# Two mixer layers: feed-forward, long convolution, local, biased and cross attention

A Trainium2 kernel in raw Bass, and a series of changes to it. Each change is traced through the code, then its result is given.

Each engine runs its own queue through a `Fori` over two layers; activations stay in SBUF in `xT`, and weights arrive in units of 128 partitions through four `raw` buffers. For every unit the scalar engine writes the rounded part `wh`, the vector engine writes the remainder `wl`, and the PE forms three products per 128-row slice in a PSUM bank. The semaphores `high_ready`, `split_ready`, `unit_done` and `evac` count units, with offsets of `UNITS` = 184 per layer, and the four `landed` semaphores count 16 for each load of their buffer, so each wait names the unit whose buffer or bank it needs. In the cross-attention stage the memory is split into `memH` and `memL`; keys are formed with the weights stationary into `kX`, values with the memory stationary into `VX`, and `rsm` and `tmp[3]` carry the memory's normalisation. The gpsimd queue loads filter constants, bias strips and the memory once earlier stages have released the shared regions.

## The inputs

The reference program's inputs, by name, type and shape:

~~~text
x: float32 [1, 512, 1024]
mem: float32 [1, 256, 1024]
norm_g: float32 [2, 10, 1024]
w_in: float32 [2, 1024, 3072]
w_out: float32 [2, 1024, 1024]
na_rpb: float32 [2, 6, 15, 31]
t5_table: float32 [32, 6]
hy_conv_w: float32 [2, 3, 768]
hy_conv_b: float32 [2, 768]
hy_f_w1: float32 [2, 33, 64]
hy_f_b1: float32 [2, 64]
hy_f_w2: float32 [2, 64, 64]
hy_f_b2: float32 [2, 64]
hy_f_w3: float32 [2, 64, 64]
hy_f_b3: float32 [2, 64]
hy_f_w4: float32 [2, 64, 512]
hy_freq: float32 [2, 64]
hy_decay: float32 [2, 512]
hy_skip: float32 [2, 256]
xa_wq: float32 [2, 1024, 1024]
xa_wkv: float32 [2, 1024, 2048]
xa_wo: float32 [2, 1024, 1024]
ffn_w_in: float32 [2, 2, 1024, 5632]
ffn_w_out: float32 [2, 2, 2816, 1024]
~~~

## The kernel

This version passes the check below. Parts that the changes do not touch are left out, as marked.

~~~python
from contextlib import ExitStack
import math
import numpy as np
import concourse.bass as bass
from concourse import mybir
ALU = mybir.AluOpType
ACT = mybir.ActivationFunctionType
F32 = mybir.dt.float32
F32R = mybir.dt.float32r
AX = mybir.AxisListType
P = 128
LAYERS = 2
D = 1024
T = 512
DT = D // P
MEM = 256
MT = MEM // P
KVW = 512
FF = 2816
FT = FF // P
FH = FT // 2
EPS = 1e-6
ROWS, COLS = 8, 64
NA_H = 6
WC, WR = 16, 8
C_H = 6
HYT = 2
FW = 64
EMB = 33
BIG = 1e30
KEEP_BUSY = 3
LOG_EXP_SET = 6
STRIP = 7 * P
U_IN = (0, 124)
U_OUT = (44, 168)
U_HY, U_VA, U_VC, U_QA, U_KA, U_QC, U_KC = 60, 66, 69, 72, 75, 78, 81
U_WO, U_XQ, U_XK, U_XV, U_XO = 84, 92, 100, 108, 116
UNITS = 184
USED0, SPLIT0, EVAC0, X0 = 2, 4, 4, 1
IT_A, IT_C, IT_X, ITEMS = 0, 24, 48, 64
GR_A, GR_C, GR_X, GROUPS = 0, 4, 8, 16
TWO_PI_HI = 6.28125
TWO_PI_LO = 2 * math.pi - TWO_PI_HI
ROUND = 1.5 * 2.0 ** 23
PI_IN = 3.1415925
G0, CW0, CB0, SK0, NPAR = 0, 80, 98, 104, 106
PRE = (0, 2, 5, 8)
POST = (1, 4, 7, 9)
G_GROUP, G_MEM = 3, 6
NA_START = (0, 8, 24, 32)
NA_CHUNKS = (0, 8, 16, 24, 32, 40, 48)
def build(nc, x, mem, par, w_first, w_second, w_proj, rpb, t5, fw1, fw23, fw4, fvec, decay,
          k_emb, k_fwd, k_inv, k_time, k_namask, k_hot, k_lnn, k_eye, out):
    with ExitStack() as ctx:
        def sb(name, shape, dt=F32):
            return ctx.enter_context(nc.sbuf_tensor(name, shape, dt))
        def sem(name):
            return ctx.enter_context(nc.semaphore(name))
        bank = [ctx.enter_context(nc.psum_tensor(f"bank{i}", [P, 512], F32)) for i in range(8)]
# ... lines 60 to 77 left out
        def overlay(*sets):
            return [over(s) for s in sets]
        base = nc.sbuf_base if not callable(nc.sbuf_base) else nc.sbuf_base()
        def place(parts):
            made = {}
            with ExitStack() as st:
                for name, shape, dt in parts:
                    made[name] = st.enter_context(nc.sbuf_tensor(name, shape, dt))
            return made
# ... lines 87 to 95 left out
            ("w1", [P, FW], F32), ("w2", [P, FW], F32), ("w3", [P, FW], F32), ("w4", [P, 512], F32),
            ("fv", [P, 8], F32), ("tneg", [P, 4], F32)])
        at = place([
            ("qA", [P, 3, T], F32), ("kA", [P, 3, T], F32), ("vt", [P, 3, T], F32),
            ("VA", [P, 7, 384], F32), ("biasA", [P, 3, NA_H, 256], F32), ("qC", [P, 3, T], F32),
            ("kC", [P, 3, T], F32), ("VC", [P, 4, 384], F32), ("strip", [P, C_H, STRIP], F32)])
        ac = place([
            ("over_qA", [P, 3, T], F32), ("over_kA", [P, 3, T], F32), ("kCh", [P, 3, T], F32R),
            ("over_VA", [P, 7, 384], F32), ("qCh", [P, 3, T], F32R), ("over_biases", [P, 2, NA_H, 256], F32),
            ("qCl", [P, 3, T], F32R), ("kCl", [P, 3, T], F32R)])
        xa = place([
            ("memT", [P, DT, MEM], F32), ("memH", [P, DT, MEM], F32R), ("memL", [P, DT, MEM], F32R),
            ("qX", [P, DT, T], F32), ("kX", [P, DT, MEM], F32),
            ("VX", [P, MT, D], F32), ("yx", [P, DT, T], F32)])
        st = place([("hot", [P, 1024], F32), ("lnn", [P, 1024], F32),
                    ("t5s", [P, 8], F32)])
        strip = at["strip"]
        rstrip = strip[:].rearrange("p h n -> p (h n)")[:, 0:NA_H * 384].rearrange(
            "p (h r c) -> p h r c", h=NA_H, r=WR)
        amask = strip[:].rearrange("p h n -> p (h n)")[:, NA_H * 384:NA_H * 384 + 768].rearrange(
            "p (y n) -> p y n", y=3)
        scratch = nc.dram_tensor("bias_of_distance", (C_H, 1024), F32, kind="Internal").ap()
        region = ctx.enter_context(nc.sbuf_tensor("region", [P, 2 * FT * T], F32))
        assert region is not None
        on = sb("on", [P, T])
# ... lines 121 to 191 left out
        o_read = sem("o_read")
        g_sq = sem("g_sq")
        g_log = sem("g_log")
        hyrs = sem("hyrs")
        g_rs = sem("g_rs")
        o_ready = sem("o_ready")
        ot_mm = sem("ot_mm")
        oh_ready = sem("oh_ready")
        o_split = sem("o_split")
        mem_loaded = sem("mem_loaded")
        memh_ready = sem("memh_ready")
        mem_ready = sem("mem_ready")
        s_mact = sem("s_mact")
        s_msq = sem("s_msq")
        s_mmm = sem("s_mmm")
        mem_log = sem("mem_log")
        rsm_ready = sem("rsm_ready")
        s_t5 = sem("s_t5")
        s_t5b = sem("s_t5b")
        scratch_out = sem("scratch_out")
        stored = sem("stored")
        passed = sem("passed")
        def wait_apart(e, sem_, value):
            e.wait_ge(sem_, value).then_inc(passed, 1)
        def wait_unit(e, L, u):
            e.wait_ge(unit_done, L * UNITS + u + 1 + USED0)
        def high(e, L, u, k, it=0):
            e.wait_ge(landed[u % 4], (L * (UNITS // 4) + (u // 4 + 1) + it) * 16)
            e.wait_ge(unit_done, L * UNITS + 4 * it + (u - 1 + USED0))
            e.activation(wh[u % 2][:, 0:k * P], raw[u % 4][:, 0:k * P], ACT.Copy).then_inc(high_ready, 1)
        def low(e, L, u, k, it=0):
            e.wait_ge(high_ready, L * UNITS + 4 * it + (u + 1))
            e.tensor_tensor(wl[u % 2][:, 0:k * P], raw[u % 4][:, 0:k * P],
                            wh[u % 2][:, 0:k * P].bitcast(F32), ALU.subtract).then_inc(split_ready, 1)
        block = ctx.enter_context(nc.Block())
        @block.sync
        def _(e):
            def load(L, u, src, k, it=0):
                e.wait_ge(split_ready, L * UNITS + 4 * it + (u - 3 + SPLIT0))
                e.dma_start(raw[u % 4][:, 0:k * P], src).then_inc(landed[u % 4], 16)
            for k in range(DT):
                e.dma_start(xT[:, k, :], x[k]).then_inc(x_loaded, 16)
            with e.Fori(0, LAYERS) as L:
                def ffn(f):
                    with e.Fori(0, FT // 2) as it:
                        for j in range(4):
                            load(L, U_IN[f] + j, w_first[bass.ds(L * 88 + it * 4 + (f * 44 + j), 1)].rearrange(
                                "a p n -> (a p) n"), DT, it)
                    with e.Fori(0, 4) as it:
                        for j in range(4):
                            load(L, U_OUT[f] + j, w_second[bass.ds(L * 32 + it * 4 + (f * 16 + j), 1)].rearrange(
                                "a p n -> (a p) n"), FH, it)
                ffn(0)
                with e.Fori(0, 16) as it:
                    for j in range(4):
                        load(L, U_HY + j, w_proj[bass.ds(L * 64 + it * 4 + j, 1)].rearrange(
                            "a p n -> (a p) n"), DT, it)
                ffn(1)
            for k in range(DT):
                e.wait_ge(x_ready, LAYERS * 32 - 7 + k + X0)
                e.dma_start(out[k], xT[:, k, :]).then_inc(stored, 16)
            e.wait_ge(stored, 16 * DT)
        @block.tensor
        def _(e):
            def unit(L, u, k, rH, rL, it=0, dest=None, first=True, last=True, n=T, k0=0):
                b = bank[u % 4 if dest is None else dest]
                e.wait_ge(split_ready, L * UNITS + 4 * it + (u + 1 + SPLIT0))
                if first:
                    e.wait_ge(evac, L * UNITS + 4 * it + (u - 3 + EVAC0))
                for kk in range(k):
                    cut = slice(kk * P, kk * P + P)
                    e.matmul(b[:, 0:n], wh[u % 2][:, cut], rH(k0 + kk), start=first and kk == 0, stop=False)
                    e.matmul(b[:, 0:n], wh[u % 2][:, cut], rL(k0 + kk), start=False, stop=False)
                    mm = e.matmul(b[:, 0:n], wl[u % 2][:, cut], rH(k0 + kk), start=False,
                                  stop=last and kk == k - 1)
                mm.then_inc(unit_done, 1)
            def memory_values(L, j):
                u, block, part = U_XV + j, j // 4, j % 4
                e.wait_ge(split_ready, L * UNITS + (u + 1 + SPLIT0))
                if part == 0:
                    e.wait_ge(evac, L * UNITS + (u - (4 if block else 2) + EVAC0))
                for m in range(MT):
                    b = bank[2 * block + m]
                    for kk in range(2):
                        k = 2 * part + kk
                        hi, lo = (xa[n][:, k, m * P:m * P + P] for n in ("memH", "memL"))
                        cut = slice(kk * KVW, kk * KVW + KVW)
                        e.matmul(b[:], hi, wh[u % 2][:, cut], start=k == 0, stop=False)
                        e.matmul(b[:], hi, wl[u % 2][:, cut], start=False, stop=False)
                        mm = e.matmul(b[:], lo, wh[u % 2][:, cut], start=False, stop=k == DT - 1)
                mm.then_inc(unit_done, 1)
            def u_of(k):
                return uH[:, k, :]
            def ul_of(k):
                return uL[:, k, :]
            def first_units(L, u, a):
                for n in range(2):
                    e.wait_ge(split_ready, L * UNITS + (u + n + 1 + SPLIT0))
                    e.wait_ge(evac, L * UNITS + (u + n - 3 + EVAC0))
                for k in range(DT):
                    e.wait_ge(u_ready, L * 32 + (a * 8 + k + 1))
                    cut = slice(k * P, k * P + P)
                    for n in range(2):
                        b, w = bank[(u + n) % 4], (u + n) % 2
                        e.matmul(b[:], wh[w][:, cut], uH[:, k, :], start=k == 0, stop=False)
                        e.matmul(b[:], wh[w][:, cut], uL[:, k, :], start=False, stop=False)
                        mm = e.matmul(b[:], wl[w][:, cut], uH[:, k, :], start=False, stop=k == DT - 1)
                        if k == DT - 1:
                            mm.then_inc(unit_done, 1)
            def presum_mm(L, a):
                e.wait_ge(preacc, L * 32 + (a * 8 + DT))
                e.matmul(bank[6][:], ones[:], tmp[3][:], start=True, stop=True).then_inc(presum, 1)
            def postsum_mm(L, a):
                e.wait_ge(postacc, L * 32 + (a * 8 + DT))
                e.matmul(bank[7][:], ones[:], tmp[0][:], start=True, stop=True).then_inc(postsum, 1)
            def ffn(L, f):
                first_units(L, U_IN[f], 3 * f)
                unit(L, U_IN[f] + 2, DT, u_of, ul_of)
                presum_mm(L, 3 * f)
# ... lines 311 to 320 left out
            def attention(L, part, steps):
# ... lines 322 to 324 left out
                def ih(t):
                    return (t // 6 % 4, t % 6) if t < IT_X else ((t - IT_X) // 4, t % 4)
                for s in steps:
                    if s < n:
                        t = first + s
                        kind, (i, h) = kind_of(t), ih(t)
                        if part == "mixer" and s < 2:
                            e.wait_ge(evac, L * UNITS + (U_KC + s + EVAC0))
                        if kind == "C" and s == IT_C:
                            e.wait_ge(c_split, L * 6 + 6)
                        if s >= 2:
                            e.wait_ge(prob_ready, L * ITEMS + (t - 1))
                        S = bank[t % 2]
# ... lines 338 to 341 left out
                        else:
# ... lines 343 to 349 left out
                            else:
# ... lines 351 to 353 left out
                                mm = e.matmul(S[:], ql[lo:lo + 64, j, cut], kh[lo:lo + 64, j, :],
                                              start=False, stop=True)
                        mm.then_inc(score_mm, 1)
                    if part == "mixer" and 2 <= s < 7:
                        for _ in range(KEEP_BUSY):
# ... lines 359 to 372 left out
                    if 0 <= s3 < n:
# ... lines 374 to 382 left out
                        O = bank[4 + g % 2]
# ... lines 384 to 412 left out
            with e.Fori(0, LAYERS) as L:
# ... lines 414 to 442 left out
                for part in range(2):
                    for half in range(2):
                        for kt in (2 * half, 2 * half + 1):
                            for m in range(4):
                                rhs = hy["even"][:, m, :] if part == 0 else hy["taps"][:, m, 256:512]
                                mm = e.matmul(bank[4 + 2 * part + half][:, kt % 2 * 256:kt % 2 * 256 + 256],
                                              hy["fwd"][:, part, m, kt * P:kt * P + P], rhs,
                                              start=m == 0, stop=m == 3)
                        mm.then_inc(filt_mm, 1)
                e.wait_ge(filt_ready, L * 4 + 4)
                for part in range(2):
                    for half in range(2):
                        for kt in (2 * half, 2 * half + 1):
                            for m in range(4):
                                mm = e.matmul(bank[6 - 2 * part + half][:, kt % 2 * 256:kt % 2 * 256 + 256],
                                              hy["fwd"][:, part, m, kt * P:kt * P + P], hy["zt"][:, m, :],
                                              start=m == 0, stop=m == 3)
                        mm.then_inc(z_mm, 1)
                e.wait_ge(prod, L * 12 + 12)
                e.wait_ge(inv_loaded, L * 16 + 16)
                for c in range(HYT):
                    for part in range(2):
                        for kt in range(4):
                            mm = e.matmul(bank[4 + c][:], hy["taps"][:, kt, part * 256 + c * P:part * 256 + c * P + P],
                                          hy["inv"][:, part, kt, :], start=part + kt == 0, stop=part == 1 and kt == 3)
                    mm.then_inc(y_mm, 1)
                for c in range(HYT):
                    e.wait_ge(hysq, L * 2 + c + 1)
                    mm = e.matmul(bank[6][:], ones[:], tmp[4 + c][:], start=c == 0, stop=c == 1)
                mm.then_inc(hysum, 1)
                def turn_values(j):
                    e.wait_ge(evac, L * UNITS + (U_VA + j + 1 + EVAC0))
                    vt = at["vt"][:, j % 3, :]
                    if j < 3:
                        for half in range(2):
                            if j >= 1:
                                e.wait_ge(vt_out, L * 9 + 2 * j - 1 + half)
                            for n, c in enumerate(NA_CHUNKS[4 * half:4 * half + 4]):
                                mm = e.transpose(bank[4 + half][:, n * P:n * P + P], vt[:, c * ROWS:c * ROWS + P], eye[:])
                            mm.then_inc(vt_mm, 1)
                    else:
                        b = (4, 5, 4)[j - 3]
                        e.wait_ge(vt_out, L * 9 + (5, 6, 7)[j - 3])
                        for n in range(4):
                            mm = e.transpose(bank[b][:, n * P:n * P + P], vt[:, n * P:n * P + P], eye[:])
                        mm.then_inc(vt_mm, 1)
                for j in range(18):
                    unit(L, U_VA + j, DT, u_of, ul_of)
# ... lines 491 to 497 left out
                e.wait_ge(o_split, L * 32 + 24)
                for j in range(8):
                    unit(L, U_WO + j, DT, u_of, ul_of)
                postsum_mm(L, 1)
                first_units(L, U_XQ, 2)
                for j in range(2, 8):
                    unit(L, U_XQ + j, DT, u_of, ul_of)
                    if j == 2:
                        presum_mm(L, 2)
                    if j == 4:
                        e.wait_ge(s_msq, L * 16 + 16)
                        for m in range(MT):
                            e.matmul(bank[7][:, m:m + 1], tmp[2][:, m * P:m * P + P], ones[:, 0:1],
                                     start=True, stop=True)
                        e.matmul(bank[7][:, MEM:2 * MEM], ones[:], tmp[2][:, 0:MEM],
                                 start=True, stop=True).then_inc(s_mmm, 1)
                e.wait_ge(mem_ready, L * 8 + 8)
                for j in range(8):
                    unit(L, U_XK + j, DT, lambda k: xa["memH"][:, k, :], lambda k: xa["memL"][:, k, :], n=MEM)
                for j in range(8):
                    memory_values(L, j)
                e.wait_ge(evac, L * UNITS + (U_XO + EVAC0))
                attention(L, "cross", range(22))
                e.wait_ge(o_split, L * 32 + 32)
                for j in range(8):
                    unit(L, U_XO + j, DT, u_of, ul_of)
                postsum_mm(L, 2)
                ffn(L, 1)
        @block.scalar
        def _(e):
            def load_log_exp():
                e.add_instruction(mybir.InstLoadActFuncSet(act_func_set_id=LOG_EXP_SET, ins=[], outs=[],
                                                           name=nc.get_next_instruction_name()))
            def prenorm(L, a, u):
                for k in range(DT):
                    e.wait_ge(x_ready, L * 32 + ((a * 8 - 7 + k if a else 0) + X0))
                    e.activation(uH[:, k, :], xT[:, k, :], ACT.Copy,
                                 scale=pr[:, G0 + PRE[a] * 8 + k:G0 + PRE[a] * 8 + k + 1]).then_inc(uh_ready, 1)
                for k in range(DT):
                    if k >= 2:
                        e.wait_ge(preacc, L * 32 + (a * 8 + k - 1))
                    e.activation(tmp[4 + k % 2][:], xT[:, k, :], ACT.Square).then_inc(presq, 1)
                    if k == 1:
                        high(e, L, u + 2, DT)
                high(e, L, u + 3, DT)
            def pre_rs(L, a):
                e.wait_ge(presum, L * 4 + (a + 1))
                e.activation(rs[:], bank[6][:], ACT.Ln, scale=1.0 / D, bias=epsc[:, 0:1]).then_inc(prelog, 1)
                e.wait_ge(prelog, L * 4 + (a + 1))
                e.activation(rs[:], rs[:], ACT.Exp, scale=-0.5).then_inc(rs_ready, 1)
            def post_rs(L, a):
                half = a in (0, 3)
                e.wait_ge(postsum, L * 4 + (a + 1))
                e.activation(rsp[:], bank[7][:], ACT.Ln, scale=(4.0 if half else 1.0) / D,
                             bias=epsc[:, 1:2] if half else epsc[:, 0:1]).then_inc(postlog, 1)
                e.wait_ge(postlog, L * 4 + (a + 1))
                e.activation(rsp[:], rsp[:], ACT.Exp, scale=-0.5).then_inc(rsp_ready, 1)
            def y_tile(L, a, j, src, dst, inc, it=None):
                k = j if it is None else 2 * it + j
                if it is None and j >= 2:
                    e.wait_ge(postacc, L * 32 + (a * 8 + j - 1))
                e.activation(tmp[4 + j % 2][:], src[:], ACT.Square).then_inc(postsq, 1)
                e.activation(dst, src[:], ACT.Copy).then_inc(evac, inc)
            def ffn(L, f):
                a = 3 * f
# ... lines 563 to 568 left out
                def pair(q, it, ahead):
                    p = L * 44 + 2 * it + (f * 22 + q)
                    if ahead:
                        high(e, L, U_IN[f] + 2 * q + 2, DT, it)
                    e.wait_ge(gate_scaled, p + 1)
                    e.activation(tmp[q][:], tmp[q][:], ACT.Silu).then_inc(silu_ready, 1)
                    if ahead:
                        high(e, L, U_IN[f] + 2 * q + 3, DT, it)
                    e.wait_ge(hid_ready, p + 1)
                    e.activation(hH[:, bass.ds((2 * it + q) * T, T)], tmp[2 + q][:], ACT.Copy).then_inc(hidh_ready, 1)
                pair(0, 0, False)
                pair(1, 0, True)
# ... lines 581 to 589 left out
                def tile(q, it, ahead):
                    u = U_OUT[f] + 2 * q
                    if ahead:
                        high(e, L, u + 2, FH, it)
                        high(e, L, u + 3, FH, it)
                    else:
                        e.wait_ge(unit_done, L * UNITS + 4 * it + (u + 2 + USED0))
                    e.wait_ge(postacc, L * 32 + 2 * it + (a * 8 + q - 1)) if not (isinstance(it, int) and it == 0) else None
                    e.activation(tmp[4 + q][:], bank[2 * q][:], ACT.Square).then_inc(postsq, 1)
                    e.activation(yf[:, bass.ds(2 * it + q, 1), :].rearrange("p a n -> p (a n)"), bank[2 * q][:],
                                 ACT.Copy).then_inc(evac, 2)
# ... lines 601 to 673 left out
            with e.Fori(0, LAYERS) as L:
# ... lines 675 to 679 left out
                for j in range(2, 6):
# ... lines 681 to 688 left out
                    else:
# ... lines 690 to 693 left out
                        for m in range(4):
                            if m >= 2:
                                e.wait_ge(taps_ready, L * 7 + m - 1)
                            e.activation(tmp[1 + m % 2][:], tmp[0][:], ACT.Exp,
                                         scale=hy["tneg"][:, m:m + 1]).then_inc(window, 1)
                for n in range(2):
                    e.wait_ge(zt_mm, L * 2 + n + 1)
                    e.activation(hy["zt"][:, 2 * n:2 * n + 2, :], bank[4 + n][:].rearrange("p (k c) -> p k c", k=2),
                                 ACT.Copy).then_inc(zt_ready, 1)
                for n in range(4):
                    e.wait_ge(filt_mm, L * 4 + n + 1)
                    e.activation(hy["filt"][:, n // 2, n % 2 * 2:n % 2 * 2 + 2, :],
                                 bank[4 + n][:].rearrange("p (k c) -> p k c", k=2), ACT.Copy).then_inc(filt_ready, 1)
                for c in range(HYT):
                    e.wait_ge(hyout, L * 6 + 2 * c + 2)
                    e.activation(tmp[4 + c][:], yb[c][:], ACT.Square).then_inc(hysq, 1)
                e.wait_ge(hysum, L + 1)
                e.activation(rsp[:], bank[6][:], ACT.Ln, scale=1.0 / (HYT * P), bias=epsc[:, 0:1]).then_inc(hylog, 1)
                e.wait_ge(hylog, L + 1)
                e.activation(rsp[:], rsp[:], ACT.Exp, scale=-0.5).then_inc(hyrs, 1)
                for j in range(18):
                    if j < 16:
                        high(e, L, U_VA + j + 2, DT)
                    if 1 <= j <= 3:
                        for half in range(2):
                            e.wait_ge(vt_mm, L * 9 + 2 * (j - 1) + half + 1)
                            w = 4 - half
                            e.activation(at["VA"][:, 4 * half:4 * half + w, (j - 1) * P:j * P],
                                         bank[4 + half][:, 0:w * P].rearrange("p (n c) -> p n c", n=w),
                                         ACT.Copy).then_inc(vt_out, 1)
                    elif 4 <= j <= 6:
                        e.wait_ge(vt_mm, L * 9 + j + 3)
                        e.activation(at["VC"][:, :, (j - 4) * P:(j - 3) * P],
                                     bank[(4, 5, 4)[j - 4]][:].rearrange("p (n c) -> p n c", n=4),
                                     ACT.Copy).then_inc(vt_out, 1)
                    if j in (15, 16):
                        attention(L, "mixer", [j - 15])
                attention(L, "mixer", range(2, 55))
                def out_tiles(base, a):
                    for j in range(8):
                        if j < 6:
                            high(e, L, base + j + 2, DT)
                        else:
                            wait_unit(e, L, base + j)
                        y_tile(L, a, j, bank[(base + j) % 4], xa["yx"][:, j, :], 1)
                    post_rs(L, a)
# ... lines 740 to 744 left out
                for j in range(24):
# ... lines 746 to 749 left out
                    if j < 8:
                        e.activation(xa["memH"][:, j, :], xa["memT"][:, j, :], ACT.Copy,
                                     scale=pr[:, G0 + G_MEM * 8 + j:G0 + G_MEM * 8 + j + 1]).then_inc(memh_ready, 1)
                    if j < 4:
                        if j >= 2:
                            e.wait_ge(s_msq, L * 16 + 4 * j - 4)
                        e.activation(tmp[4 + j % 2][:].rearrange("p (k m) -> p k m", k=2),
                                     xa["memT"][:, 2 * j:2 * j + 2, :], ACT.Square).then_inc(s_mact, 1)
                    if j == 5:
                        e.wait_ge(s_mmm, L + 1)
                        e.activation(rsm[:], bank[7][:, 0:MT], ACT.Ln, scale=1.0 / D,
                                     bias=epsc[:, 0:1]).then_inc(mem_log, 1)
                        e.activation(tmp[3][:, 0:MEM], bank[7][:, MEM:2 * MEM], ACT.Ln, scale=1.0 / D,
                                     bias=epsc[:, 0:1]).then_inc(mem_log, 1)
                        e.wait_ge(mem_log, L * 2 + 2)
                        e.activation(rsm[:], rsm[:], ACT.Exp, scale=-0.5).then_inc(rsm_ready, 1)
                        e.activation(tmp[3][:, 0:MEM], tmp[3][:, 0:MEM], ACT.Exp, scale=-0.5).then_inc(rsm_ready, 1)
                high(e, L, U_XO, DT)
                high(e, L, U_XO + 1, DT)
                attention(L, "cross", range(22))
                out_tiles(U_XO, 2)
                high(e, L, U_IN[1], DT)
                high(e, L, U_IN[1] + 1, DT)
                prenorm(L, 3, U_IN[1])
                ffn(L, 1)
        @block.vector
        def _(e):
            def update(L, a, k, y):
                t = tmp[1 + k % 2]
                e.scalar_tensor_tensor(t[:], y[:, k, :], pr[:, G0 + POST[a] * 8 + k:G0 + POST[a] * 8 + k + 1],
                                       rsp[:], ALU.mult, ALU.mult).then_inc(y_scaled, 1)
                e.wait_ge(y_scaled, L * 32 + (a * 8 + k + 1))
                e.tensor_tensor(xT[:, k, :], xT[:, k, :], t[:], ALU.add).then_inc(x_ready, 1)
            def low_u(L, a, k):
                e.wait_ge(uh_ready, L * 32 + (a * 8 + k + 1))
                e.scalar_tensor_tensor(uL[:, k, :], xT[:, k, :], pr[:, G0 + PRE[a] * 8 + k:G0 + PRE[a] * 8 + k + 1],
                                       uH[:, k, :].bitcast(F32), ALU.mult, ALU.subtract).then_inc(u_ready, 1)
            def post_rs(L, a):
                e.wait_ge(rsp_ready, L * 4 + (a + 1))
            def pre_rs(L, a):
                wait_apart(e, rs_ready, L * 4 + (a + 1))
            def add_pre(L, a, u):
                for k in range(DT):
                    n = L * 32 + (a * 8 + k)
                    e.wait_ge(presq, n + 1)
                    if k == 0:
                        e.tensor_copy(tmp[3][:], tmp[4][:]).then_inc(preacc, 1)
                    else:
                        e.wait_ge(preacc, n)
                        e.tensor_tensor(tmp[3][:], tmp[3][:], tmp[4 + k % 2][:], ALU.add).then_inc(preacc, 1)
                    if k == 1:
                        low(e, L, u + 2, DT)
                low(e, L, u + 3, DT)
            def boundary(L, a, y, u):
                post_rs(L, a)
                for k in range(DT + 1):
                    if k < DT:
                        update(L, a, k, y)
                    if k >= 1:
                        e.wait_ge(x_ready, L * 32 + (a * 8 + k + X0))
                        low_u(L, a + 1, k - 1)
                add_pre(L, a + 1, u)
                pre_rs(L, a + 1)
            def add_square(L, a, j, it=0):
                n = L * 32 + 2 * it + (a * 8 + j)
                e.wait_ge(postsq, n + 1)
                if j == 0 and isinstance(it, int) and it == 0:
                    e.tensor_copy(tmp[0][:], tmp[4][:]).then_inc(postacc, 1)
                else:
                    e.wait_ge(postacc, n)
                    e.tensor_tensor(tmp[0][:], tmp[0][:], tmp[4 + j % 2][:], ALU.add).then_inc(postacc, 1)
# ... lines 821 to 860 left out
                def tile(q, it, ahead):
                    u = U_OUT[f] + 2 * q
                    if ahead:
                        low(e, L, u + 2, FH, it)
                        low(e, L, u + 3, FH, it)
                    add_square(L, a, q, it)
# ... lines 867 to 873 left out
            def attention(L, part, steps):
# ... lines 875 to 878 left out
                for s in steps:
                    if s < n:
# ... lines 881 to 884 left out
                        S = bank[t % 2]
# ... lines 886 to 959 left out
            def yx_free(L):
                return rsq
# ... lines 962 to 973 left out
            with e.Fori(0, LAYERS) as L:
# ... lines 975 to 1061 left out
                for j in range(18):
# ... lines 1063 to 1066 left out
                    if j < 6:
# ... lines 1068 to 1070 left out
                        if j < 3:
                            e.tensor_tensor(by_column(dst), by_row(b[:]), by_row(rs[:]), ALU.mult).then_inc(evac, 1)
                        else:
                            e.tensor_tensor(dst, b[:], rs[:], ALU.mult).then_inc(evac, 1)
                    elif j < 9:
                        def grid(ap):
                            return ap.rearrange("p (r i c) -> p i r c", r=ROWS, i=4)
                        back = at["qA"][:, j - 6, ::-1].rearrange("p (i r c) -> p i r c", i=4, r=ROWS)[:, ::-1]
                        e.tensor_tensor(back, grid(b[:]), grid(rsq[:]), ALU.mult).then_inc(evac, 1)
                    elif j < 12:
                        e.tensor_tensor(by_column(at["kA"][:, j - 9, :]), by_row(b[:]), by_row(rs[:]),
                                        ALU.mult).then_inc(evac, 1)
                    elif j < 15:
                        back = at["qC"][:, j - 12, ::-1].rearrange("p (i n) -> p i n", i=4)[:, ::-1]
                        e.tensor_tensor(back, b[:].rearrange("p (i n) -> p i n", i=4),
                                        rsq[:].rearrange("p (i n) -> p i n", i=4), ALU.mult).then_inc(evac, 1)
                    else:
                        e.tensor_tensor(at["kC"][:, j - 15, :], b[:], rs[:], ALU.mult).then_inc(evac, 1)
                    if j == 15:
                        e.wait_ge(bias_ready, L * 18 + 18)
# ... lines 1091 to 1093 left out
                def out_tiles(base, a):
                    for j in range(8):
                        if j < 6:
                            low(e, L, base + j + 2, DT)
                        add_square(L, a, j)
# ... lines 1099 to 1102 left out
                for j in range(24):
# ... lines 1104 to 1111 left out
                    if j < 4:
                        for n in range(2):
                            c = 2 * j + n
                            sq = tmp[4 + j % 2][:, n * MEM:n * MEM + MEM]
                            e.wait_ge(s_mact, L * 4 + j + 1)
                            if c == 0:
                                e.tensor_copy(tmp[2][:, 0:MEM], sq).then_inc(s_msq, 2)
                            else:
                                e.wait_ge(s_msq, L * 16 + 2 * c)
                                e.tensor_tensor(tmp[2][:, 0:MEM], tmp[2][:, 0:MEM], sq, ALU.add).then_inc(s_msq, 2)
                    if j < 8:
                        wait_unit(e, L, U_XQ + j)
                        e.scalar_tensor_tensor(xa["qX"][:, j, :], bank[(U_XQ + j) % 4][:], -1.0 / 16, rs[:],
                                               ALU.mult, ALU.mult).then_inc(evac, 1)
                    elif j < 16:
                        if j == 8:
                            wait_apart(e, rsm_ready, L * 2 + 2)
                        wait_unit(e, L, U_XQ + j)
                        e.tensor_tensor(xa["kX"][:, j - 8, :], bank[(U_XQ + j) % 4][:, 0:MEM], tmp[3][:, 0:MEM],
                                        ALU.mult).then_inc(evac, 1)
                    elif j % 4 == 3:
                        block = (j - 16) // 4
                        wait_unit(e, L, U_XQ + j)
                        for m in range(MT):
                            e.tensor_scalar(xa["VX"][:, m, block * KVW:(block + 1) * KVW],
                                            bank[2 * block + m][:], rsm[:, m:m + 1], None,
                                            ALU.mult).then_inc(evac, 2)
                low(e, L, U_XO, DT)
                low(e, L, U_XO + 1, DT)
                attention(L, "cross", range(22))
                out_tiles(U_XO, 2)
                low(e, L, U_IN[1], DT)
                low(e, L, U_IN[1] + 1, DT)
                boundary(L, 2, xa["yx"], U_IN[1])
                ffn(L, 1)
                post_rs(L, 3)
                for k in range(DT):
                    if k >= 2:
# ... lines 1150 to 1152 left out
        def _(e):
            e.dma_start(st["hot"][0:32, :], k_hot).then_inc(setup_loaded, 16)
            e.dma_start(st["lnn"][0:C_H, :], k_lnn).then_inc(setup_loaded, 16)
            e.dma_start(st["t5s"][0:32, 0:C_H], t5).then_inc(setup_loaded, 16)
            e.dma_start(eye[:], k_eye).then_inc(setup_loaded, 16)
            e.wait_ge(s_t5b, 2)
            e.dma_start(scratch, st["lnn"][0:C_H, :]).then_inc(scratch_out, 16)
            e.wait_ge(scratch_out, 16)
            with e.Fori(0, LAYERS) as L:
                one = bass.ds(L, 1)
                wait_apart(e, x_ready, L * 32 + X0)
                e.dma_start(pr[:], par[one].rearrange("a p n -> (a p) n")).then_inc(params_loaded, 16)
                small = [(hy["fv"][0:FW, 0:4], fvec[one].rearrange("a p n -> (a p) n")),
                         (hy["w1"][0:EMB, :], fw1[one].rearrange("a p n -> (a p) n")),
                         (hy["emb"][0:EMB, :], k_emb),
                         (hy["w2"][0:FW, :], fw23[bass.ds(2 * L, 1)].rearrange("a p n -> (a p) n")),
                         (hy["w3"][0:FW, :], fw23[bass.ds(2 * L + 1, 1)].rearrange("a p n -> (a p) n")),
                         (hy["w4"][0:FW, :], fw4[one].rearrange("a p n -> (a p) n")),
                         (hy["tneg"][:], k_time)]
                wait_apart(e, unit_done, L * UNITS + (U_HY + USED0))
                for dst, src in small:
                    e.dma_start(dst, src).then_inc(hy_small, 16)
                for part in range(2):
                    e.dma_start(hy["fwd"][:, part], k_fwd[part]).then_inc(hy_loaded, 16)
                wait_apart(e, preacc, L * 32 + 16)
                e.dma_start(tmp[0][:], decay[one].to_broadcast([P, 512])).then_inc(hy_loaded, 16)
                e.dma_start(hy["inv"][:], k_inv).then_inc(inv_loaded, 16)
                wait_apart(e, hyout, L * 6 + 4)
                e.dma_start(amask, k_namask).then_inc(strips_loaded, 16)
                for h in range(NA_H):
                    for r in range(WR):
                        e.dma_start(rstrip[r * 16:r * 16 + 16, h],
                                    bass.AP(tensor=rpb.tensor, offset=L * (NA_H * 960) + (h * 960 + r * 64),
                                            ap=[[1, 16], [64, WR], [1, 48]])).then_inc(strips_loaded, 16)
                e.wait_ge(strips_loaded, L * (16 * 49) + 16 * 49)
                for y, c0 in enumerate((16, 8, 0)):
                    for h in range(NA_H):
                        e.tensor_tensor(by_column(at["biasA"][:, y, h, :]), by_column(amask[:, y, :]),
                                        rstrip[:, h, :, c0:c0 + 32], ALU.subtract).then_inc(bias_ready, 1)
                wait_apart(e, bias_ready, L * 18 + 18)
                e.dma_start(strip[:], bass.AP(tensor=scratch.tensor, offset=0,
                                              ap=[[1, P], [1024, C_H], [1, STRIP]])).then_inc(c_strip_loaded, 16)
                wait_apart(e, o_split, L * 32 + 24)
                e.dma_start(xa["memT"][:], mem).then_inc(mem_loaded, 16)
def by_row(ap):
    return ap.rearrange("p (r c) -> p r c", r=ROWS)
def by_column(ap):
    return ap.rearrange("p (c r) -> p r c", r=ROWS)
def kind_of(t):
    return "A" if t < IT_C else "C" if t < IT_X else "X"
def chunks_of(t):
    return 4 if kind_of(t) == "C" else 2
def splits_before(g):
    return 3 * g if g <= GR_X else 24 + g - GR_X
def x_out(t, g):
    i, pair = g // 2, g % 2
    return t[:, 4 * pair:4 * pair + 4, i * P:i * P + P]
def ac_out(t, kind, i, c):
    k = c if kind == "A" else 5 + c
    if kind == "A":
        dst = t[:, k, :].rearrange("p (r i c) -> p r i c", r=ROWS, i=4)[:, :, i, :]
        return dst, lambda b: b[:, c * P:c * P + P][:, ::-1].rearrange("p (r c) -> p r c", r=ROWS), k
    return t[:, k, i * P:i * P + P], lambda b: b[:, c * P:c * P + P][:, ::-1], k
def t5_bucket(rel):
    half, exact = 16, 8
    n = np.abs(rel)
    far = exact + (np.log(np.maximum(n, 1) / exact) / math.log(1024 / exact) * (half - exact)).astype(np.int32)
    far = np.minimum(far, half - 1)
    return np.where(rel > 0, half, 0) + np.where(n < exact, n, far)
def constants():
# ... lines 1223 to 1229 left out
    def tiles(a):
        return a.reshape(4, P, T).transpose(1, 0, 2)
# ... lines 1232 to 1250 left out
    return dict(k_emb=emb, k_fwd=fwd, k_inv=inv, k_time=time, k_namask=mask, k_hot=hot,
                k_lnn=np.tile(lnn, (C_H, 1)), k_eye=np.eye(P, dtype=f))
def columns(w, k):
    lead = w.shape[:-2]
    n = w.shape[-1] // P
    w = w.reshape(*lead, k, P, n, P)
    m = len(lead)
    w = w.transpose(*range(m), m + 2, m + 1, m, m + 3)
    return w.reshape(*lead, n, P, k * P)
def lay_out(i):
# ... lines 1261 to 1263 left out
    g = i["norm_g"].reshape(LAYERS, 10, DT, P).transpose(0, 3, 1, 2).reshape(LAYERS, P, 80)
    cw = i["hy_conv_w"].reshape(LAYERS, 3, 6, P).transpose(0, 3, 1, 2).reshape(LAYERS, P, 18)
    cb = i["hy_conv_b"].reshape(LAYERS, 6, P).transpose(0, 2, 1)
    sk = i["hy_skip"].reshape(LAYERS, HYT, P).transpose(0, 2, 1)
    a["par"] = np.concatenate([g, cw, cb, sk], -1)
    first = columns(i["ffn_w_in"], DT)
    first = first.reshape(LAYERS, 2, 2, FT, P, D).transpose(0, 1, 3, 2, 4, 5)
    a["w_first"] = first.reshape(LAYERS * 88, P, D)
    second = i["ffn_w_out"].reshape(LAYERS, 2, 2, FH, P, DT, P).transpose(0, 1, 5, 2, 4, 3, 6)
    a["w_second"] = second.reshape(LAYERS * 32, P, FH * P)
    w_in = columns(i["w_in"], DT)
    order = [9, 10, 11, 12, 13, 14, 6, 7, 8, 21, 22, 23, 0, 1, 2, 3, 4, 5, 15, 16, 17, 18, 19, 20]
    wk, wv = i["xa_wkv"][..., :D], i["xa_wkv"][..., D:]
    values = wv.reshape(LAYERS, DT // 2, 2, P, D // KVW, KVW).transpose(0, 4, 1, 3, 2, 5)
    values = values.reshape(LAYERS, 8, P, D)
    a["w_proj"] = np.concatenate([w_in[:, order], columns(i["w_out"], DT), columns(i["xa_wq"], DT),
                                  columns(wk, DT), values, columns(i["xa_wo"], DT)], 1
                                 ).reshape(LAYERS * 64, P, D)
    rpb = np.zeros((LAYERS, NA_H, 15, 64), i["na_rpb"].dtype)
    rpb[..., 16:47] = i["na_rpb"]
    a["rpb"] = rpb.reshape(-1)
    a["t5"] = i["t5_table"]
    a["fw1"] = i["hy_f_w1"]
    a["fw23"] = np.stack([i["hy_f_w2"], i["hy_f_w3"]], 1).reshape(LAYERS * 2, FW, FW)
    a["fw4"] = i["hy_f_w4"]
    a["fvec"] = np.stack([i["hy_f_b1"], i["hy_f_b2"], i["hy_f_b3"], i["hy_freq"]], -1)
    a["decay"] = i["hy_decay"]
    return a
ORDER = ("x", "mem", "par", "w_first", "w_second", "w_proj", "rpb", "t5", "fw1", "fw23", "fw4", "fvec", "decay",
         "k_emb", "k_fwd", "k_inv", "k_time", "k_namask", "k_hot", "k_lnn", "k_eye")
def kernel(**inputs):
# ... lines 1295 to 1300 left out
    for name in ORDER:
        a = np.ascontiguousarray(data[name])
        arrays["in_" + name] = a
        args.append(nc.dram_tensor("in_" + name, a.shape, mybir.dt.from_np(a.dtype), kind="ExternalInput").ap())
    args.append(nc.dram_tensor("out_x", (DT, P, T), F32, kind="ExternalOutput").ap())
# ... lines 1306 to 1309 left out
~~~

## The check

Each version is built for the chip and then run in the instruction-level simulator with its race detector on. The run must end, and the outputs must be finite and agree with the reference within bounds. A version can fail by a data race (a PSUM bank conflict among them), a semaphore race, a deadlock, NaN or inf, wrong values, a read of memory that it has not written, or a refusal by the build. The simulator fills memory that was never written with NaN and refuses most reads of bytes that still belong to an earlier tile.

## Change 1, to the kernel above

~~~diff
--- before.py
+++ after.py
@@ -105,7 +105,7 @@
             ("qCl", [P, 3, T], F32R), ("kCl", [P, 3, T], F32R)])
         xa = place([
             ("memT", [P, DT, MEM], F32), ("memH", [P, DT, MEM], F32R), ("memL", [P, DT, MEM], F32R),
-            ("qX", [P, DT, T], F32), ("kX", [P, DT, MEM], F32),
+            ("qX", [P, DT, T], F32), ("kX", [P, DT, MEM], F32), ("kT", [P, MT, D], F32),
             ("VX", [P, MT, D], F32), ("yx", [P, DT, T], F32)])
         st = place([("hot", [P, 1024], F32), ("lnn", [P, 1024], F32),
                     ("t5s", [P, 8], F32)])
@@ -201,6 +201,8 @@
         mem_loaded = sem("mem_loaded")
         memh_ready = sem("memh_ready")
         mem_ready = sem("mem_ready")
+        kt_mm = sem("kt_mm")
+        kt_out = sem("kt_out")
         s_mact = sem("s_mact")
         s_msq = sem("s_msq")
         s_mmm = sem("s_mmm")
@@ -265,13 +267,13 @@
                     mm = e.matmul(b[:, 0:n], wl[u % 2][:, cut], rH(k0 + kk), start=False,
                                   stop=last and kk == k - 1)
                 mm.then_inc(unit_done, 1)
-            def memory_values(L, j):
-                u, block, part = U_XV + j, j // 4, j % 4
+            def memory_unit(L, j):
+                u, block, part = U_XK + j, j // 4, j % 4
                 e.wait_ge(split_ready, L * UNITS + (u + 1 + SPLIT0))
                 if part == 0:
                     e.wait_ge(evac, L * UNITS + (u - (4 if block else 2) + EVAC0))
                 for m in range(MT):
-                    b = bank[2 * block + m]
+                    b = bank[2 * (block % 2) + m]
                     for kk in range(2):
                         k = 2 * part + kk
                         hi, lo = (xa[n][:, k, m * P:m * P + P] for n in ("memH", "memL"))
@@ -507,15 +509,25 @@
                     if j == 4:
                         e.wait_ge(s_msq, L * 16 + 16)
                         for m in range(MT):
-                            e.matmul(bank[7][:, m:m + 1], tmp[2][:, m * P:m * P + P], ones[:, 0:1],
-                                     start=True, stop=True)
-                        e.matmul(bank[7][:, MEM:2 * MEM], ones[:], tmp[2][:, 0:MEM],
-                                 start=True, stop=True).then_inc(s_mmm, 1)
+                            mm = e.matmul(bank[7][:, m:m + 1], tmp[2][:, m * P:m * P + P], ones[:, 0:1],
+                                          start=True, stop=True)
+                        mm.then_inc(s_mmm, 1)
                 e.wait_ge(mem_ready, L * 8 + 8)
-                for j in range(8):
-                    unit(L, U_XK + j, DT, lambda k: xa["memH"][:, k, :], lambda k: xa["memL"][:, k, :], n=MEM)
-                for j in range(8):
-                    memory_values(L, j)
+                for j in range(16):
+                    memory_unit(L, j)
+                    if j >= 8 and j % 2 == 1:
+                        n = (j - 9) // 2
+                        if n == 0:
+                            e.wait_ge(evac, L * UNITS + (U_XV + EVAC0))
+                        if n >= 2:
+                            e.wait_ge(kt_out, L * 4 + n - 1)
+                        for c in range(2):
+                            for m in range(MT):
+                                at_ = c * MEM + m * P
+                                mm = e.transpose(bank[4 + n % 2][:, at_:at_ + P],
+                                                 xa["kT"][:, m, (2 * n + c) * P:(2 * n + c) * P + P], eye[:])
+                        mm.then_inc(kt_mm, 1)
+                e.wait_ge(kt_out, L * 4 + 4)
                 e.wait_ge(evac, L * UNITS + (U_XO + EVAC0))
                 attention(L, "cross", range(22))
                 e.wait_ge(o_split, L * 32 + 32)
@@ -759,11 +771,14 @@
                         e.wait_ge(s_mmm, L + 1)
                         e.activation(rsm[:], bank[7][:, 0:MT], ACT.Ln, scale=1.0 / D,
                                      bias=epsc[:, 0:1]).then_inc(mem_log, 1)
-                        e.activation(tmp[3][:, 0:MEM], bank[7][:, MEM:2 * MEM], ACT.Ln, scale=1.0 / D,
-                                     bias=epsc[:, 0:1]).then_inc(mem_log, 1)
-                        e.wait_ge(mem_log, L * 2 + 2)
+                        e.wait_ge(mem_log, L + 1)
                         e.activation(rsm[:], rsm[:], ACT.Exp, scale=-0.5).then_inc(rsm_ready, 1)
-                        e.activation(tmp[3][:, 0:MEM], tmp[3][:, 0:MEM], ACT.Exp, scale=-0.5).then_inc(rsm_ready, 1)
+                    if j >= 17 and j % 2 == 1:
+                        n = (j - 17) // 2
+                        e.wait_ge(kt_mm, L * 4 + n + 1)
+                        e.activation(xa["kX"][:, 2 * n:2 * n + 2, :],
+                                     bank[4 + n % 2][:].rearrange("p (c m) -> p c m", c=2),
+                                     ACT.Copy).then_inc(kt_out, 1)
                 high(e, L, U_XO, DT)
                 high(e, L, U_XO + 1, DT)
                 attention(L, "cross", range(22))
@@ -1273,11 +1288,10 @@
     a["w_second"] = second.reshape(LAYERS * 32, P, FH * P)
     w_in = columns(i["w_in"], DT)
     order = [9, 10, 11, 12, 13, 14, 6, 7, 8, 21, 22, 23, 0, 1, 2, 3, 4, 5, 15, 16, 17, 18, 19, 20]
-    wk, wv = i["xa_wkv"][..., :D], i["xa_wkv"][..., D:]
-    values = wv.reshape(LAYERS, DT // 2, 2, P, D // KVW, KVW).transpose(0, 4, 1, 3, 2, 5)
-    values = values.reshape(LAYERS, 8, P, D)
-    a["w_proj"] = np.concatenate([w_in[:, order], columns(i["w_out"], DT), columns(i["xa_wq"], DT),
-                                  columns(wk, DT), values, columns(i["xa_wo"], DT)], 1
+    kv = i["xa_wkv"].reshape(LAYERS, DT // 2, 2, P, 2 * D // KVW, KVW).transpose(0, 4, 1, 3, 2, 5)
+    kv = kv.reshape(LAYERS, 16, P, D)
+    a["w_proj"] = np.concatenate([w_in[:, order], columns(i["w_out"], DT), columns(i["xa_wq"], DT), kv,
+                                  columns(i["xa_wo"], DT)], 1
                                  ).reshape(LAYERS * 64, P, D)
     rpb = np.zeros((LAYERS, NA_H, 15, 64), i["na_rpb"].dtype)
     rpb[..., 16:47] = i["na_rpb"]
~~~

The change has the PE compute the cross-attention keys like the values, with the memory stationary, then transpose them from a new buffer `kT` on their way to `kX`, and regroups the host weights to match. Two things are to be checked: whether `kT` holds the scaled keys before the transposes read it, and whether the increments of `rsm_ready` reach each value that the vector block waits for.

`kT` is new in this diff, and the only added line that accesses it is the read `xa["kT"][:, m, (2 * n + c) * P:(2 * n + c) * P + P]`. The vector block has no hunk: at `j` = 8 to 15 it still stores `xa["kX"][:, j - 8, :]`. So `kT` never receives keys. Its first read stands behind `evac` at `U_XV + EVAC0` = 112. Units 0 to 99 bring that count to 104, and the other eight come from vector steps at `j` = 8 and later.

`rsm_ready` now gets one increment a layer, from the `Exp` on `rsm`; the one on `tmp[3]` is deleted. At `j == 8` the vector executes `wait_apart(e, rsm_ready, L * 2 + 2)`, which in layer 0 needs 2 and finds 1. The next increment lies in the scalar queue's layer 1. A parked vector issues no further `low`, so the PE stops at the `split_ready` wait in `memory_unit` and `unit_done` stands still. The scalar then stops too, since `high` for a unit u needs `unit_done` at u + 1. The scalar queue never enters layer 1, and the circle closes before the unwritten `kT` is read.

Verdict: it deadlocks.

Result: the version deadlocked.

~~~text
DeadlockException: Deadlock detected!
simulate(): machine quiescent with 30 timeline(s) still parked — deadlock:
  core 0 I-3085: parked on DeviceAcquire { device: Engine { engine: PE, component: WAIT_STAGE }, role: OTHER, parts: DeviceParts { mask: 65535, mode: 0 } }
  core 0 I-3085: parked on SemWait { wait: SyncWait { sync_type: semaphore, id: 108, ant_name: Some("split_ready"), wait_mode: sem_ge_reg, wait_value: None, wait_reg: Some("PE_tmp_3082") }, receive_overhead_ns: 29 }
  core 0 I-3086: parked on DeviceAcquire { device: Engine { engine: PE, component: WAIT_STAGE }, role: OTHER, parts: DeviceParts { mask: 65535, mode: 0 } }
  core 0 I-3087: parked on DeviceAcquire { device: Engine { engine: PE, component: WAIT_STAGE }, role: OTHER, parts: DeviceParts { mask: 65535, mode: 0 } }
[cut]
~~~

## Change 2, to the kernel above

~~~diff
--- before.py
+++ after.py
@@ -105,7 +105,7 @@
             ("qCl", [P, 3, T], F32R), ("kCl", [P, 3, T], F32R)])
         xa = place([
             ("memT", [P, DT, MEM], F32), ("memH", [P, DT, MEM], F32R), ("memL", [P, DT, MEM], F32R),
-            ("qX", [P, DT, T], F32), ("kX", [P, DT, MEM], F32),
+            ("qX", [P, DT, T], F32), ("kX", [P, DT, MEM], F32), ("kT", [P, MT, D], F32),
             ("VX", [P, MT, D], F32), ("yx", [P, DT, T], F32)])
         st = place([("hot", [P, 1024], F32), ("lnn", [P, 1024], F32),
                     ("t5s", [P, 8], F32)])
@@ -201,6 +201,8 @@
         mem_loaded = sem("mem_loaded")
         memh_ready = sem("memh_ready")
         mem_ready = sem("mem_ready")
+        kt_mm = sem("kt_mm")
+        kt_out = sem("kt_out")
         s_mact = sem("s_mact")
         s_msq = sem("s_msq")
         s_mmm = sem("s_mmm")
@@ -265,13 +267,13 @@
                     mm = e.matmul(b[:, 0:n], wl[u % 2][:, cut], rH(k0 + kk), start=False,
                                   stop=last and kk == k - 1)
                 mm.then_inc(unit_done, 1)
-            def memory_values(L, j):
-                u, block, part = U_XV + j, j // 4, j % 4
+            def memory_unit(L, j):
+                u, block, part = U_XK + j, j // 4, j % 4
                 e.wait_ge(split_ready, L * UNITS + (u + 1 + SPLIT0))
                 if part == 0:
                     e.wait_ge(evac, L * UNITS + (u - (4 if block else 2) + EVAC0))
                 for m in range(MT):
-                    b = bank[2 * block + m]
+                    b = bank[2 * (block % 2) + m]
                     for kk in range(2):
                         k = 2 * part + kk
                         hi, lo = (xa[n][:, k, m * P:m * P + P] for n in ("memH", "memL"))
@@ -507,15 +509,25 @@
                     if j == 4:
                         e.wait_ge(s_msq, L * 16 + 16)
                         for m in range(MT):
-                            e.matmul(bank[7][:, m:m + 1], tmp[2][:, m * P:m * P + P], ones[:, 0:1],
-                                     start=True, stop=True)
-                        e.matmul(bank[7][:, MEM:2 * MEM], ones[:], tmp[2][:, 0:MEM],
-                                 start=True, stop=True).then_inc(s_mmm, 1)
+                            mm = e.matmul(bank[7][:, m:m + 1], tmp[2][:, m * P:m * P + P], ones[:, 0:1],
+                                          start=True, stop=True)
+                        mm.then_inc(s_mmm, 1)
                 e.wait_ge(mem_ready, L * 8 + 8)
-                for j in range(8):
-                    unit(L, U_XK + j, DT, lambda k: xa["memH"][:, k, :], lambda k: xa["memL"][:, k, :], n=MEM)
-                for j in range(8):
-                    memory_values(L, j)
+                for j in range(16):
+                    memory_unit(L, j)
+                    if j >= 8 and j % 2 == 1:
+                        n = (j - 9) // 2
+                        if n == 0:
+                            e.wait_ge(evac, L * UNITS + (U_XV + EVAC0))
+                        if n >= 2:
+                            e.wait_ge(kt_out, L * 4 + n - 1)
+                        for c in range(2):
+                            for m in range(MT):
+                                at_ = c * MEM + m * P
+                                mm = e.transpose(bank[4 + n % 2][:, at_:at_ + P],
+                                                 xa["kT"][:, m, (2 * n + c) * P:(2 * n + c) * P + P], eye[:])
+                        mm.then_inc(kt_mm, 1)
+                e.wait_ge(kt_out, L * 4 + 4)
                 e.wait_ge(evac, L * UNITS + (U_XO + EVAC0))
                 attention(L, "cross", range(22))
                 e.wait_ge(o_split, L * 32 + 32)
@@ -759,11 +771,14 @@
                         e.wait_ge(s_mmm, L + 1)
                         e.activation(rsm[:], bank[7][:, 0:MT], ACT.Ln, scale=1.0 / D,
                                      bias=epsc[:, 0:1]).then_inc(mem_log, 1)
-                        e.activation(tmp[3][:, 0:MEM], bank[7][:, MEM:2 * MEM], ACT.Ln, scale=1.0 / D,
-                                     bias=epsc[:, 0:1]).then_inc(mem_log, 1)
-                        e.wait_ge(mem_log, L * 2 + 2)
+                        e.wait_ge(mem_log, L + 1)
                         e.activation(rsm[:], rsm[:], ACT.Exp, scale=-0.5).then_inc(rsm_ready, 1)
-                        e.activation(tmp[3][:, 0:MEM], tmp[3][:, 0:MEM], ACT.Exp, scale=-0.5).then_inc(rsm_ready, 1)
+                    if j >= 17 and j % 2 == 1:
+                        n = (j - 17) // 2
+                        e.wait_ge(kt_mm, L * 4 + n + 1)
+                        e.activation(xa["kX"][:, 2 * n:2 * n + 2, :],
+                                     bank[4 + n % 2][:].rearrange("p (c m) -> p c m", c=2),
+                                     ACT.Copy).then_inc(kt_out, 1)
                 high(e, L, U_XO, DT)
                 high(e, L, U_XO + 1, DT)
                 attention(L, "cross", range(22))
@@ -1123,18 +1138,15 @@
                         wait_unit(e, L, U_XQ + j)
                         e.scalar_tensor_tensor(xa["qX"][:, j, :], bank[(U_XQ + j) % 4][:], -1.0 / 16, rs[:],
                                                ALU.mult, ALU.mult).then_inc(evac, 1)
-                    elif j < 16:
-                        if j == 8:
-                            wait_apart(e, rsm_ready, L * 2 + 2)
+                    elif j % 4 == 3:
+                        block = (j - 8) // 4
+                        dst = xa["kT"] if block < 2 else xa["VX"]
                         wait_unit(e, L, U_XQ + j)
-                        e.tensor_tensor(xa["kX"][:, j - 8, :], bank[(U_XQ + j) % 4][:, 0:MEM], tmp[3][:, 0:MEM],
-                                        ALU.mult).then_inc(evac, 1)
-                    elif j % 4 == 3:
-                        block = (j - 16) // 4
-                        wait_unit(e, L, U_XQ + j)
+                        if block == 0:
+                            wait_apart(e, rsm_ready, L + 1)
                         for m in range(MT):
-                            e.tensor_scalar(xa["VX"][:, m, block * KVW:(block + 1) * KVW],
-                                            bank[2 * block + m][:], rsm[:, m:m + 1], None,
+                            e.tensor_scalar(dst[:, m, block % 2 * KVW:(block % 2 + 1) * KVW],
+                                            bank[2 * (block % 2) + m][:], rsm[:, m:m + 1], None,
                                             ALU.mult).then_inc(evac, 2)
                 low(e, L, U_XO, DT)
                 low(e, L, U_XO + 1, DT)
~~~

The change computes the cross-attention keys with the memory stationary, scales them into a new buffer `kT`, and has the PE transpose them into banks that the scalar engine copies to `kX`. Two things are to be checked: whether each `memory_unit` finds its bank pair evacuated under its `evac` wait, and whether `w_proj` stores the key units in the row and column layout that `memory_unit` slices.

With `EVAC0` = 4, `evac` stands at 104 once units 0 to 99 are read out. Each memory block then adds 4, because two `tensor_scalar` instructions each carry `.then_inc(evac, 2)`. The part-0 waits are 102 for block 0, 104 for block 1, 108 for block 2 and 112 for block 3. Blocks 0 and 2 share banks 0 and 1, and 108 is reached only after both reads of block 0. Blocks 1 and 3 share banks 2 and 3, and 112 follows both reads of block 1. Every bank pair is free when reused.

`memory_unit` takes memory slice `k = 2 * part + kk` against `slice(kk * KVW, kk * KVW + KVW)`, so it expects two row slices of 512 output columns in each unit. The key units are still `columns(wk, DT)`, which lays out eight row slices of 128 columns. In unit `U_XK`, weight columns 128 to 255 should be row slice 0, outputs 128 to 255, but hold row slice 1, outputs 0 to 127. Both layouts are 128 by 1024, so nothing objects. Memory slice 0 is multiplied by rows of slices 1, 2 and 3, and the keys, scores and output are wrong.

Verdict: it gives wrong values.

Result: the version gave wrong values.

~~~text
output 0 (1, 512, 1024): relative error 8.010e-01 (under 2e-2 is asked for); farthest at (0, 143, 72): -5.6432671546936035 for 4.772782325744629
~~~

## Change 3, to the kernel above

~~~diff
--- before.py
+++ after.py
@@ -16,6 +16,7 @@
 MEM = 256
 MT = MEM // P
 KVW = 512
+HALF = 256
 FF = 2816
 FT = FF // P
 FH = FT // 2
@@ -253,6 +254,15 @@
             e.wait_ge(stored, 16 * DT)
         @block.tensor
         def _(e):
+            def products(b, still_h, still_l, hi, lo, n, first, last):
+                halves = [slice(c, c + HALF) for c in range(0, n, HALF)]
+                for c in halves:
+                    e.matmul(b[:, c], still_h, hi[:, c], start=first and c.start == 0, stop=False)
+                for c in halves:
+                    e.matmul(b[:, c], still_h, lo[:, c], start=False, stop=False)
+                for c in halves:
+                    mm = e.matmul(b[:, c], still_l, hi[:, c], start=False, stop=last and c.stop == n)
+                return mm
             def unit(L, u, k, rH, rL, it=0, dest=None, first=True, last=True, n=T, k0=0):
                 b = bank[u % 4 if dest is None else dest]
                 e.wait_ge(split_ready, L * UNITS + 4 * it + (u + 1 + SPLIT0))
@@ -260,10 +270,8 @@
                     e.wait_ge(evac, L * UNITS + 4 * it + (u - 3 + EVAC0))
                 for kk in range(k):
                     cut = slice(kk * P, kk * P + P)
-                    e.matmul(b[:, 0:n], wh[u % 2][:, cut], rH(k0 + kk), start=first and kk == 0, stop=False)
-                    e.matmul(b[:, 0:n], wh[u % 2][:, cut], rL(k0 + kk), start=False, stop=False)
-                    mm = e.matmul(b[:, 0:n], wl[u % 2][:, cut], rH(k0 + kk), start=False,
-                                  stop=last and kk == k - 1)
+                    mm = products(b, wh[u % 2][:, cut], wl[u % 2][:, cut], rH(k0 + kk), rL(k0 + kk), n,
+                                  first and kk == 0, last and kk == k - 1)
                 mm.then_inc(unit_done, 1)
             def memory_values(L, j):
                 u, block, part = U_XV + j, j // 4, j % 4
@@ -276,9 +284,7 @@
                         k = 2 * part + kk
                         hi, lo = (xa[n][:, k, m * P:m * P + P] for n in ("memH", "memL"))
                         cut = slice(kk * KVW, kk * KVW + KVW)
-                        e.matmul(b[:], hi, wh[u % 2][:, cut], start=k == 0, stop=False)
-                        e.matmul(b[:], hi, wl[u % 2][:, cut], start=False, stop=False)
-                        mm = e.matmul(b[:], lo, wh[u % 2][:, cut], start=False, stop=k == DT - 1)
+                        mm = products(b, hi, lo, wh[u % 2][:, cut], wl[u % 2][:, cut], KVW, k == 0, k == DT - 1)
                 mm.then_inc(unit_done, 1)
             def u_of(k):
                 return uH[:, k, :]
@@ -293,9 +299,8 @@
                     cut = slice(k * P, k * P + P)
                     for n in range(2):
                         b, w = bank[(u + n) % 4], (u + n) % 2
-                        e.matmul(b[:], wh[w][:, cut], uH[:, k, :], start=k == 0, stop=False)
-                        e.matmul(b[:], wh[w][:, cut], uL[:, k, :], start=False, stop=False)
-                        mm = e.matmul(b[:], wl[w][:, cut], uH[:, k, :], start=False, stop=k == DT - 1)
+                        mm = products(b, wh[w][:, cut], wl[w][:, cut], uH[:, k, :], uL[:, k, :], T,
+                                      k == 0, k == DT - 1)
                         if k == DT - 1:
                             mm.then_inc(unit_done, 1)
             def presum_mm(L, a):
~~~

The change moves the three-matmul groups of `unit`, `memory_values` and `first_units` into a helper `products`, which issues each product as 256-column halves. Two things are to be checked: whether the second half of a bank starts from fresh sums when `start` is set on the first half alone, and whether `products` multiplies the same operand pairs as before in `memory_values`, where the memory is stationary.

For `n` = 512, `halves` holds columns 0 to 255 and 256 to 511. `start` is true on the first matmul of the group alone, at `c.start == 0`. The stationary slice has 128 columns, so the output covers all four quadrants. On the page "PSUM — Partial Sum Buffer", the Trainium skill says that such a matmul clears the written bits of the whole 2 KiB bank, and that a later matmul without the flag overwrites where a bit is clear. The next instruction writes columns 256 to 511 with `start=False`, finds clear bits and overwrites. The two remaining rounds add to both halves. No other start enters the bank before `stop` at `c.stop == n`, so both halves hold fresh sums.

`memory_values` calls `products(b, hi, lo, wh[u % 2][:, cut], wl[u % 2][:, cut], KVW, ...)`. Thus `still_h` is `memH`, `still_l` is `memL`, and the moving pair is `wh`, `wl`. The three rounds are `memH` by `wh`, `memH` by `wl` and `memL` by `wh`, the pairs of the removed lines. `k == 0` and `k == DT - 1` occur once per bank, at parts 0 and 3, so each bank opens and closes one group.

Verdict: it passes the check.

Result: the version passed the check.
